# A change to a kernel

A Trainium2 kernel in raw Bass. Each change is traced through the code before it is run; then its result is given, and at the end why.

## The inputs

From the reference program:

~~~python
D_MODEL = 1024
BATCH = 1
SEQ = 512
DEPTH = 1
GRID_W = 64
CTX_LEN = 256
SSD_HEADS = 8
SSD_HEAD_DIM = 64
SSD_INNER = SSD_HEADS * SSD_HEAD_DIM
SSD_STATE = 64
SSD_GROUPS = 2
SSD_CONV = 5
SSD_XBC = SSD_INNER + 2 * SSD_GROUPS * SSD_STATE
SSD_COLS = SSD_INNER + SSD_XBC + 2 * SSD_HEADS
HG_HEADS = 4
HG_DK = 128
HG_DV = 128
HG_INNER = HG_HEADS * HG_DV
HG_COLS = 5 * HG_INNER
D_MIX = SSD_INNER + HG_INNER
IN_COLS = SSD_COLS + HG_COLS
CHUNK = 64
N_EXPERTS = 32
TOP_K = 4
D_FF = D_MODEL
SWIGLU_ALPHA = 1.702
SWIGLU_LIMIT = 7.0
MOE_BLOCK = 128
EPS = 1e-6
kernel_name = 'hybrid_ssd_hgrn2_moe_diffusion_block'
_drawn_inputs = setup_inputs
def setup_inputs(seed: int = 0) -> dict:
    key = jax.random.key(seed)
    ks = jax.random.split(key, 26)
    f32 = jnp.float32
    nrm = lambda k, shape, s: jax.random.normal(k, shape, f32) * s
    dt0 = jnp.exp(jax.random.uniform(ks[10], (DEPTH, 2, SSD_HEADS), f32, math.log(1e-3), math.log(1e-1)))
    return {
        'x': nrm(ks[0], (BATCH, SEQ, D_MODEL), 1.0),
        'c': nrm(ks[1], (BATCH, D_MODEL), 1.0),
        'ctx': nrm(ks[2], (BATCH, CTX_LEN, D_MODEL), 1.0),
        'c_ctx': nrm(ks[3], (D_MODEL,), 1.0),
        'ada_w': nrm(ks[4], (DEPTH, D_MODEL, 6 * D_MODEL), 0.5 * D_MODEL ** -0.5),
        'ada_b': nrm(ks[5], (DEPTH, 6 * D_MODEL), 0.02),
        'mix_pre_norm': 1.0 + nrm(ks[6], (DEPTH, D_MODEL), 0.02),
        'mix_post_norm': 1.0 + nrm(ks[7], (DEPTH, D_MODEL), 0.02),
        'w_in': nrm(ks[8], (DEPTH, D_MODEL, IN_COLS), D_MODEL ** -0.5),
        'w_out': nrm(ks[9], (DEPTH, D_MIX, D_MODEL), D_MIX ** -0.5),
        'ssd_conv_w': nrm(ks[11], (DEPTH, SSD_CONV, SSD_XBC), SSD_CONV ** -0.5),
        'ssd_conv_b': nrm(ks[12], (DEPTH, SSD_XBC), 0.02),
        'ssd_dt_bias': dt0 + jnp.log(-jnp.expm1(-dt0)),
        'ssd_a_log': jnp.log(jax.random.uniform(ks[13], (DEPTH, 2, SSD_HEADS), f32, 1.0, 16.0)),
        'ssd_d': 1.0 + nrm(ks[14], (DEPTH, SSD_HEADS), 0.1),
        'ssd_norm': 1.0 + nrm(ks[15], (DEPTH, SSD_INNER), 0.02),
        'hg_lb': 1.0 + nrm(ks[16], (DEPTH + 1, 2, HG_INNER), 0.1),
        'hg_norm': 1.0 + nrm(ks[17], (DEPTH, HG_INNER), 0.02),
        'ffn_pre_norm': 1.0 + nrm(ks[18], (DEPTH, D_MODEL), 0.02),
        'ffn_post_norm': 1.0 + nrm(ks[19], (DEPTH, D_MODEL), 0.02),
        'router_w': nrm(ks[20], (DEPTH, D_MODEL, N_EXPERTS), D_MODEL ** -0.5),
        'router_b': nrm(ks[21], (DEPTH, N_EXPERTS), 0.01),
        'moe_w1': nrm(ks[22], (DEPTH, N_EXPERTS, D_MODEL, 2 * D_FF), D_MODEL ** -0.5),
        'moe_b1': nrm(ks[23], (DEPTH, N_EXPERTS, 2 * D_FF), 0.02),
        'moe_w2': nrm(ks[24], (DEPTH, N_EXPERTS, D_FF, D_MODEL), D_FF ** -0.5),
        'moe_b2': nrm(ks[25], (DEPTH, N_EXPERTS, D_MODEL), 0.02),
    }
def setup_inputs(seed=0):
    import zlib
    import numpy as np
    out = dict(_drawn_inputs(seed))
    spreads = {}
    factors = {'ctx': 5.511,
     'c_ctx': 6.275,
     'mix_pre_norm': 2.938,
     'mix_post_norm': 3.113,
     'ssd_conv_b': 3.393,
     'ssd_norm': 4.904,
     'hg_lb': 8.0,
     'hg_norm': 5.884,
     'ffn_post_norm': 25.707,
     'router_b': 4.283,
     'moe_b1': 8.0,
     'moe_b2': 8.0,
     'ssd_d': 2.751}
    for name, (base, spread) in spreads.items():
        noise = np.random.default_rng([zlib.crc32(name.encode()), seed]).standard_normal(out[name].shape)
        drawn = base * np.exp(spread * noise) if base else spread * noise
        out[name] = __import__('jax').numpy.asarray(drawn.astype(out[name].dtype))
    for name, factor in factors.items():
        out[name] = (out[name] * factor).astype(out[name].dtype)
    return out
~~~

## The kernel

This version passes the check below. Parts that the changes do not touch are left out, as marked.

~~~python
from contextlib import ExitStack
import numpy as np
import concourse.bass as bass
from concourse import mybir
F32 = mybir.dt.float32
BF16 = mybir.dt.bfloat16
F16 = mybir.dt.float16
U32 = mybir.dt.uint32
ALU = mybir.AluOpType
ACT = mybir.ActivationFunctionType
AX = mybir.AxisListType.X
P = 128
D = 1024
KD = D // P
# ... lines 15 to 17 left out
NL, NCX = SEQ // P, CTX // P
NT = NL + NCX
# ... lines 20 to 23 left out
HH, HD = 4, 128
HIN = HH * HD
NE, TOPK, DFF = 32, 4, 1024
# ... lines 27 to 38 left out
CW = CONV - 4
CX0 = SEQ + 4
# ... lines 41 to 61 stand in the diff
CONVS = [4, 5, 0, 1, 2, 3]
BACK_G = [("g", t) for t in range(NL)]
BACK_Z = [("z", t) for t in range(NL)]
TAIL = [("ada", j) for j in range(4, 12)]
HDIRS = [[0], [0, 1], [0, 1], [1]]
HSUM = [0, 1, 3, 5, 6]
OUTS = [(n, t) for t in range(NL) for n in ("out0", "out1")]
UNITS = FIRST + HEAD + list(FILL.values()) + BACK1 + BACK_G + BACK_Z + OUTS
NU = {u: i for i, u in enumerate(UNITS)}
# ... lines 71 to 78 stand in the diff
CC, _o = {}, 0
for _n, _w in (("c", 16), ("mpre", 8), ("fpre", 8), ("cw", 30), ("cb", 6), ("adb", 48)):
# ... lines 81 to 100 left out
    m.append(np.eye(P, dtype=bool))
# ... lines 102 to 134 left out
def program(nc, x, ctx_in, cols, rows, w_ada, w_in, w_out, w_rt, w1, w2, bb, cf_in, cu_in, rc_in, out):
    with ExitStack() as es:
        sems = {}
        def sem(n):
            if n not in sems:
                sems[n] = es.enter_context(nc.semaphore(n))
            return sems[n]
# ... lines 142 to 145 left out
        ident, le, ge, gt, lt, ones, iota = [cf[:, i * P:(i + 1) * P] for i in range(7)]
# ... lines 147 to 157 left out
        so = sb("so", [P, 3, NL * HH])
        dts = sb("dts", [P, 5, NT, 16])
        ea = sb("ea", [P, 2, NL, HH])
# ... lines 161 to 164 left out
        arena = sb("arena", [P, ARENA])
# ... lines 166 to 171 left out
        def at(o, n, pat=None, **kw):
            v = arena[:, o:o + n]
            return v.rearrange(pat, **kw) if pat else v
        HT, W0, LA0, K0, CXR0 = take(KD * 768), take(8192), take(4096), take(4096), take(6 * CW)
        QV0, S0, T0, LB0, HN0 = take(5120), take(4096), take(5632), take(2048), take(4096)
# ... lines 177 to 180 left out
        la = at(LA0, 4096, "p (d c n) -> p d c n", d=2, c=NL)
        kk = at(K0, 4096, "p (d c n) -> p d c n", d=2, c=NL)
        lac = at(CXR0, 2048, "p (d c n) -> p d c n", d=2, c=NCX)
        kc = at(CXR0 + 2048, 2048, "p (d c n) -> p d c n", d=2, c=NCX)
        cv = at(CXR0, 6 * CW, "p (m n) -> p m n", m=6)
        qT = at(QV0, 2048, "p (h t) -> p h t", h=HH)
        vv = at(QV0 + 2048, 3072, "p (c n) -> p c n", c=NT)
        Gs = at(T0, 1024, "p (d h t) -> p d h t", d=2, h=HH)
        eG = at(T0 + 1024, 1024, "p (d h t) -> p d h t", d=2, h=HH)
        kT = at(T0 + 2048, 1024, "p (d h t) -> p d h t", d=2, h=HH)
        EE = at(T0 + 3072, 2048, "p (b w h t) -> p b w h t", b=2, w=2, h=HH)
        scr = at(T0 + 5120, 512, "p (h t) -> p h t", h=HH)
# ... lines 193 to 196 left out
        junk = at(T0 + 4096, 1024)
        lbraw = at(T0 + 2048, 2048)
        adaw = at(LA0, 16384, "p (l k n) -> p l k n", l=4, k=2)
        Wk = {r: at(o, 4096, "p (k n) -> p k n", k=2) for r, o in (("A", W0), ("B", W0 + 4096))}
        tk = at(T0 + 1024, 1024, "p (b n) -> p b n", b=2)
        dtT = at(T0 + 3072, NT * P)
        osb = la[:, 0]
        zz = at(LA0 + 2048, 2048, "p (c n) -> p c n", c=NL)
        gg = at(K0, 2048, "p (c n) -> p c n", c=NL)
        SS = at(K0 + 2048, 2048, "p (d c n) -> p d c n", d=2, c=NL)
        xs = at(S0, 3072, "p (t n) -> p t n", t=NT)
        Bt = at(S0 + 3072, 768, "p (t n) -> p t n", t=NT)
        vw = at(T0 + 1024, 1024, "p (b n) -> p b n", b=2)
        ES = at(T0, 2048, "p (b d h t) -> p b d h t", b=2, d=2, h=HH)
        ys = at(T0 + 2048, 1024, "p (b n) -> p b n", b=2)
        yt = at(T0 + 3072, 512)
        nidb, gtb, ltb = [at(S0 + 3904 + 64 * j, 64).bitcast(BF16) for j in range(3)]
        junk2 = at(T0 + 4608, 1024)
        mixT = at(QV0, 4096, "p (k t) -> p k t", k=KD)
        x1 = [at(o + 1024 * j, 1024) for o in (LA0, K0) for j in range(2)]
        x1n = [at(o, 1024) for o in (CXR0, CXR0 + 1024, 32768, 33792)]
# ... lines 218 to 225 stand in the diff
        HALVES = (3, 9)
        M0 = 40960
# ... lines 228 to 245 left out
        dg = at(CXR0, 2048, "p (c k t) -> p c k t", c=NL, k=TOPK)
# ... lines 247 to 254 left out
        rcv = {n: rc[:, s] for n, s in RC.items()}
# ... lines 256 to 275 left out
        M3 = at(T0 + 3456, NL * NE, "p (c e) -> p c e", c=NL)
        OH = at(T0 + 4000, NL * TOPK * NE, "p (c k e) -> p c k e", c=NL, k=TOPK)
        lg = at(T0 + 3584, NL * NE, "p (c e) -> p c e", c=NL)
        rt = at(T0 + 3712, KD * NE, "p (k e) -> p k e", k=KD)
        top = sb("top", [P, NL, 8])
        topi = sb("topi", [P, NL, 8], U32)
        topf = at(T0 + 3968, NL * 8, "p (c k) -> p c k", c=NL)
# ... lines 283 to 292 left out
        ps = [pall[:, b, :] for b in range(8)]
        xn_d = nc.dram_tensor("xn_d", (SEQ, D), F32, kind="Internal").ap()
        x1_d = nc.dram_tensor("x1_d", (SEQ, D), F32, kind="Internal").ap()
        yp_d = nc.dram_tensor("yp_d", (SEQ * TOPK, D), F32, kind="Internal").ap()
        g_d = nc.dram_tensor("g_d", (1, D), F32, kind="Internal").ap()
        ada_d = nc.dram_tensor("ada_d", (8, 512), F32, kind="Internal").ap()
        bp_d = nc.dram_tensor("bp_d", (3, NE, 3 * D), BF16, kind="Internal").ap()
# ... lines 300 to 307 left out
            def done(ins, s):
                ins.then_inc(sem(s), 1)
                n[s] = n.get(s, 0) + 1
                eng.wait_ge(sem(s), n[s])
# ... lines 312 to 314 left out
        def state(d, c):
            if c == (0, NL - 1)[d]:
                return vv[:, NL + d]
# ... lines 318 to 323 stand in the diff
        def _(sp):
            nc.sync.dma_start(cf[:], cf_in).then_inc(sem("consts_in"), 16)
# ... lines 326 to 329 left out
            def load(i):
                name, j = LOADS[i]
                for p in BEFORE[name, j] if i >= 4 else ():
                    sp.wait_ge(sem("unit_done"), LAST[p] + 1)
                if name == "ada":
                    b, l = j // 4, j % 4
                    src = w_ada[256 * l:256 * l + 256, 2048 * b:2048 * b + 2048]
                    to = adaw[:, l] if b == 0 else Wk[ROOM[name, j]]
                elif name == "out":
                    src = w_out[j]
                    to = W[ROOM[name, j]]
                else:
                    o, n = COL[name]
                    src = w_in[:, KD * o:KD * (o + n)]
                    to = W[ROOM[name, j]][:, :, 0:n]
                src = src.rearrange("(k p) n -> p k n", p=P) if name == "ada" else src.rearrange("p (k n) -> p k n", k=KD)
                nc.sync.dma_start(to, src).then_inc(sem(f"ada_in{i}" if i < 4 else f"w_in{ROOM[name, j]}"), 16)
                if LOADS[i - 2] in (("ada", 7), ("ada", 11)):
                    b = LOADS[i - 2][1] // 4 - 1
                    sp.wait_ge(sem("unit_read"), NU[LOADS[i - 2]] + 1)
                    for g in range(4):
                        nc.sync.dma_start(ada_d[4 * b + g:4 * b + g + 1, :], arow[32 * g:32 * g + 1, :]).then_inc(sem("ada_out"), 16)
            for b in range(NT // 2):
                load_x(b)
# ... lines 354 to 372 stand in the diff
            sp.wait_ge(sem("ada_out"), 16 * len(TAIL))
            nc.sync.dma_start(mf[:], ada_d.rearrange("a b -> (a b)")[D:3 * D].rearrange("(m p) -> p m", p=P),
                              allow_slow_non_contiguous=True).then_inc(sem("post_in"), 16)
            for h in range(2):
                nc.sync.dma_start(gw[:, h, :], ada_d.rearrange("a (q b) -> q (a b)", q=1)[:, 3 * D * h:3 * D * h + D].to_broadcast([P, D]))\
# ... lines 378 to 380 left out
            nc.sync.dma_start(pst, rows[:, o:o + 4096].rearrange("a (b n) -> a b n", b=4).to_broadcast([P, 4, D]))\
              .then_inc(sem("post_in"), 16)
            load(AT["out", 0])
            sp.wait_ge(sem("mix_turned"), NL)
            for j, o in enumerate((LA0, K0)):
# ... lines 386 to 394 left out
            def load_bias_heavy(e):
                nc.sync.dma_start(bpt[BIASH, :], bp_d[:, e, :].rearrange("r a n -> r (a n)")).then_inc(sem("biasH_in"), 16)
            def load_bias_light(e):
                nc.sync.dma_start(bpt[BIASL, :], bp_d[:, e, :].rearrange("r a n -> r (a n)")).then_inc(sem("biasL_in"), 16)
# ... lines 399 to 402 left out
            load(AT["out", 1])
            nc.sync.dma_start(rc, rc_in).then_inc(sem("rc_in"), 16)
            sp.wait_ge(sem("bias_stored"), 48)
            load_bias_heavy(FIRST_E)
            for c in range(NL):
# ... lines 408 to 411 left out
                if c == 2:
                    sp.wait_ge(sem("unit_done"), len(UNITS))
# ... lines 414 to 455 left out
            nc.sync.dma_start(gw2, g_d.to_broadcast([P, D])).then_inc(sem("res_in"), 16)
# ... lines 457 to 467 left out
        def _(pe):
            mm = nc.tensor.matmul
            tp = nc.tensor.transpose
            def unit(u):
                name, j = u
                i = AT[group(u)]
                if i < 4:
                    pe.wait_ge(sem(f"ada_in{i}"), 16)
                else:
                    pe.wait_ge(sem(f"w_in{ROOM[group(u)]}"), 16 * ROUND[group(u)])
# ... lines 478 to 481 left out
                elif FREED[u] >= 0:
                    pe.wait_ge(sem("unit_read"), FREED[u] + 1)
                if name == "ada":
                    l = j % 4
                    b = ps[BANK[u]]
                    w = adaw[:, l] if j < 4 else Wk[ROOM[u]]
# ... lines 488 to 495 left out
                w, b = W[ROOM[group(u)]], ps[BANK[u]]
# ... lines 497 to 503 left out
                if name == "ds":
                    pe.wait_ge(sem("unit_read"), NU["dt", 0] + 1)
                    for t in range(NT):
                        last = mm(b[:, t * 16:(t + 1) * 16], dtT[:, t * P:(t + 1) * P], quad[:, 16:32], start=True, stop=True)
# ... lines 508 to 514 stand in the diff
                        lhs = hT[:, k, a:a + P]
                        o, rhs = b, w[:, k, :]
# ... lines 517 to 520 left out
                    elif name in ("xl", "bl", "cl"):
                        a = dict(x=j * P, b=0, c=P)[name[0]]
                        o, lhs, rhs = b, w[:, k, a:a + P], hN[:, k, :]
                    elif name in ("xc", "bc"):
                        a = dict(x=j * P, b=0)[name[0]]
# ... lines 526 to 530 left out
            def ada_turn():
                pe.wait_ge(sem("unit_read"), 4)
                for m in range(4):
                    last = tp(ps[3][:, m * P:(m + 1) * P], arow[:, m * P:(m + 1) * P], ident)
                last.then_inc(sem("arow_turned"), 1)
            pe.wait_ge(sem("consts_in"), 32)
            def turn_x(t):
                pe.wait_ge(sem("x_normed"), t + 1)
                for h in range(2):
# ... lines 540 to 544 left out
                    for m in range(4):
                        last = tp(ps[5 + n % 2][:, m * P:(m + 1) * P], xt[:, t, (4 * h + m) * P:(4 * h + m + 1) * P], ident)
                    last.then_inc(sem("x_turned"), 1)
            for t in range(NT):
                turn_x(t)
            pe.wait_ge(sem("sc_ready"), 1)
# ... lines 551 to 557 stand in the diff
                pe.wait_ge(sem("la_ready"), c + 1)
                if c:
                    pe.wait_ge(sem("hu_read"), HSUM[c])
                for d in range(2):
                    for h in range(HH):
# ... lines 563 to 577 stand in the diff
                        pe.wait_ge(sem("level_read"), lv - 1)
                    for h in range(HH):
                        rhs = EE[:, lv % 2, 0, h, :] if L < 7 else qT[:, h, c * P:(c + 1) * P]
# ... lines 581 to 583 left out
                    if L == 0:
                        pe.wait_ge(sem("g_copied"), 2 * (c + 1))
# ... lines 586 to 591 stand in the diff
                        pe.wait_ge(sem("unit_read"), NU["v", c] + 1)
                        pe.wait_ge(sem("hkw"), HSUM[c + 1])
                        for d in HDIRS[c]:
                            for h in range(HH):
                                sl = slice(h * HD, (h + 1) * HD)
                                last = mm(ps[3 + d][:, sl], tk[:, d, sl], vv[:, c, sl], start=True, stop=True)
                            last.then_inc(sem("hu_done"), 1)
# ... lines 599 to 613 stand in the diff
                    pe.wait_ge(sem("hd_exp"), n)
                    far = 1 - t if t == d else None
# ... lines 616 to 620 left out
                    unit(back.pop(0))
                pe.wait_ge(sem("hkw"), n)
                for h in range(HH):
                    sl = slice(h * HD, (h + 1) * HD)
# ... lines 625 to 630 stand in the diff
            pe.wait_ge(sem("unit_read"), NU["ds", 0] + 1)
            for c in range(NL):
                if c >= 2:
                    pe.wait_ge(sem("o_sum"), c)
                for h in range(HH):
                    sl = slice(h * HD, (h + 1) * HD)
# ... lines 637 to 639 left out
            for u in back:
                unit(u)
# ... lines 642 to 653 left out
            for t in range(NT):
# ... lines 655 to 657 left out
                for m in range(5):
                    b = ps[3 + 2 * (t % 2)][:, m * P:(m + 1) * P] if m < 4 else ps[4 + 2 * (t % 2)][:, 0:P]
                    last = tp(b, cv[:, m, o:o + P], ident)
                last.then_inc(sem("xs_turned"), 1)
            def turn_out(n):
# ... lines 663 to 671 left out
                for m in range(4):
                    last = tp(ps[3][:, m * P:(m + 1) * P], src[:, m * P:(m + 1) * P], ident)
                last.then_inc(sem("mix_turned"), 1)
            back = BACK_G + BACK_Z[:2]
            pe.wait_ge(sem("xs_read"), NT)
            done = 0
            for n, (d, t) in enumerate(STEPS):
# ... lines 679 to 693 left out
                if t > 1 and back:
                    unit(back.pop(0))
# ... lines 696 to 1110 left out
        def _(act):
# ... lines 1112 to 1116 left out
            def read(u):
                name, j = u
                act.wait_ge(sem("unit_done"), NU[u] + 1)
                b = ps[BANK[u]]
                if name == "ada":
                    if j % 4 != 3:
                        if NU[u]:
                            act.wait_ge(sem("unit_read"), NU[u])
                        act.sem_inc(sem("unit_read"), 1)
                        return
                    if j > 3:
                        act.wait_ge(sem("arow_turned"), 1)
                    if j > 7:
                        act.wait_ge(sem("ada_out"), 16 * 4)
                    i = A(arow[:], b, ACT.Copy)
                elif name in ("ff", "fb"):
                    d = int(name == "fb")
                    i = A(kk[:, d, j, :] if j < NL else kc[:, d, j - NL, :], b, ACT.Sigmoid)
                elif name == "q":
                    i = A(qT[:, j, :], b, ACT.Silu)
                elif name == "v":
                    i = A(vv[:, j, :], b, ACT.Copy)
                elif name in ("xl", "bl", "cl", "xc", "bc"):
                    m = dict(x=j, b=4, c=5)[name[0]]
                    if CONVS.index(m) >= 2:
                        act.wait_ge(sem("conv_done"), CONVS.index(m) - 1)
                    else:
                        act.wait_ge(sem("raw_zeroed"), 1)
                    i = A(raw[:, m % 2, 2:2 + SEQ], b, ACT.Copy) if name[1] == "l" else \
                        A(raw[:, m % 2, 6 + SEQ:6 + SEQ + CTX], b[:, 0:CTX], ACT.Copy)
                elif name == "dt":
                    A(dtT[:, CTX:NT * P], b, ACT.Copy)
                    i = A(dtT[:, 0:CTX], ps[6][:, 0:CTX], ACT.Copy)
                elif name == "ds":
                    i = A(dts[:, 0].rearrange("p t n -> p (t n)"), b[:, 0:NT * 16], ACT.Copy)
                elif name == "g":
                    i = A(gg[:, j, :], b, ACT.Silu)
                else:
                    i = A(zz[:, j, :], b, ACT.Silu)
                i.then_inc(sem("unit_read"), 1)
# ... lines 1157 to 1177 left out
            for l in range(4):
                read(("ada", l))
            act.wait_ge(sem("mod_ready"), 2)
            act.wait_ge(sem("h_read"), 2 * NT)
            for k in range(KD):
                last = A(hN[:, k, :], hN[:, k, :], ACT.Identity, bias=mcol[:, k, 0:1], scale=Am[:, k, 0:1])
# ... lines 1184 to 1190 stand in the diff
                A(la[:, :, c, :], la[:, :, c, :], ACT.Ln).then_inc(sem("la_ready"), 1)
            def sums(c):
                if c:
                    act.wait_ge(sem("e_sub"), 7 * c)
                for d in range(2):
                    act.wait_ge(sem("g_done"), 2 * c + d + 1)
                    A(Gs[:, d].rearrange("p h t -> p (h t)"), ps[3 + d], ACT.Copy).then_inc(sem("g_copied"), 1)
            def level(c, L):
# ... lines 1199 to 1217 stand in the diff
                        act.wait_ge(sem("heq"), 2 * (c + 1))
                        for d in HDIRS[c]:
                            act.wait_ge(sem("hd_done"), HSUM[c] + HDIRS[c].index(d) + 1)
                            A(tk[:, d, :], ps[3 + d], ACT.Exp).then_inc(sem("hd_exp"), 1)
                    if L == 3 and c + 1 < NL:
                        log_decay(c + 1)
                    if L == 4:
                        for d in HDIRS[c]:
                            act.wait_ge(sem("hu_done"), HSUM[c] + HDIRS[c].index(d) + 1)
                            A(kk[:, d, c, :], ps[3 + d], ACT.Copy).then_inc(sem("hu_read"), 1)
# ... lines 1228 to 1238 stand in the diff
                    act.wait_ge(sem("hkw"), n - 1)
                act.wait_ge(sem("hd_done"), n + 1)
                A(tk[:, n % 2, :], ps[3], ACT.Exp).then_inc(sem("hd_exp"), 1)
                n += 1
                read(back.pop(0))
# ... lines 1244 to 1251 left out
            for m in range(4):
                while back[0] != ("xl", m):
                    read(back.pop(0))
                read(back.pop(0))
                read(back.pop(0))
                smooth(m)
            read(back.pop(0))
# ... lines 1259 to 1270 left out
            for c in range(NL):
                for h in range(HH):
                    sl = slice(h * HD, (h + 1) * HD)
                    done(A(junk2[:, sl], osb[:, c, sl], ACT.Square, accum_out=so[:, 0, c * HH + h:c * HH + h + 1]), "o_sq")
            act.wait_ge(sem("o_ms"), 1)
            A(so[:, 2], so[:, 1], ACT.Sqrt).then_inc(sem("o_rt"), 1)
            for u in BACK_G + BACK_Z[:2]:
                read(u)
# ... lines 1279 to 1295 left out
            def square_rows(c):
                for h in range(2):
                    u = (f"out{h}", c)
                    act.wait_ge(sem("unit_done"), NU[u] + 1)
                    last = A(junk2[:, 512 * h:512 * h + 512], ps[BANK[u]], ACT.Square, accum_out=so[:, 0, 2 * c + h:2 * c + h + 1])
                done(last, "r_sq")
                act.wait_ge(sem("r_ms"), NT + 2 * c + 1)
                A(ss[:, 2, c:c + 1], ss[:, 1, c:c + 1], ACT.Sqrt, scale=1.0 / D).then_inc(sem("r_rt"), 1)
# ... lines 1304 to 1439 left out
            for c in range(NL):
                act.wait_ge(sem("f_sum"), c + 1)
                A(junk3[:, 512:D], fo[:, c, 512:D], ACT.Square, accum_out=ss[:, 0, 4 + c:5 + c])
# ... lines 1443 to 1445 left out
                A(ss[:, 2, c:c + 1], ss[:, 1, c:c + 1], ACT.Sqrt, scale=1.0 / D).then_inc(sem("r_rt"), 1)
        @block.vector
        def _(v):
            tt, ts, stt, cp = nc.vector.tensor_tensor, nc.vector.tensor_scalar, nc.vector.scalar_tensor_tensor, nc.vector.tensor_copy
            done = chained(v)
            def mean(s, col, width, count):
                v.wait_ge(sem(f"{s}_sq"), count)
                done(ts(ss[:, 1, col], ss[:, 0, col], 1.0 / width, EPS, ALU.mult, ALU.add), f"{s}_ms")
# ... lines 1454 to 1457 left out
            def norm_x(t):
                mean("r", slice(t, t + 1), D, t + 1)
                done(ts(xt[:, t, :], xt[:, t, :], ss[:, 1, t:t + 1], None, ALU.mult), "x_normed")
            def store_x(t):
                for h in range(2):
# ... lines 1463 to 1465 left out
                    done(cp(to, ps[5 + (2 * t + h) % 2].rearrange("p (k t) -> p k t", k=4)), "h_read")
# ... lines 1467 to 1478 left out
            for k in range(KD):
                for s, o in ((1, hT[:, k, 0:CTX]), (0, hT[:, k, CTX:CTX + SEQ])):
                    last = ts(o, o, Am[:, k, s:s + 1], mcol[:, k, s:s + 1], ALU.mult, ALU.add)
                last.then_inc(sem("h_mod"), 1)
            v.wait_ge(sem("rows_in"), 16)
            done(tt(lbraw[:, 0:1024], lbraw[:, 0:1024], lbraw[:, 1024:2048], ALU.subtract), "mod_ready")
# ... lines 1485 to 1499 stand in the diff
                kd, ld = (kk[:, d, j], la[:, d, j]) if j < NL else (kc[:, d, j - NL], lac[:, d, j - NL])
# ... lines 1501 to 1512 stand in the diff
            def conv(m):
                cw, cb = colv[:, CC["cw"]], colv[:, CC["cb"]]
                r = raw[:, m % 2]
                done(ts(cv[:, m, :], r[:, 0:CW], cw[:, 5 * m:5 * m + 1], cb[:, m:m + 1], ALU.mult, ALU.add), "v_chain")
# ... lines 1517 to 1519 left out
            for c in range(NL):
# ... lines 1521 to 1524 left out
                def subtract(L, lv):
                    s = LEVELS[L]
# ... lines 1527 to 1532 left out
                    sh = list(gfl.shape)
                    mf, mb = gfl[:, :, s - 1:s].to_broadcast(sh), gbr[:, :, 0:1].to_broadcast(sh)
                    tt(qr, gfr, mf, ALU.subtract)
                    tt(ql, gbl, mb, ALU.subtract)
                    tt(kl, mf, gfl, ALU.subtract)
                    tt(kr, mb, gbr, ALU.subtract).then_inc(sem("e_sub"), 1)
                def multiply(L, lv):
                    s = LEVELS[L]
                    v.wait_ge(sem("e_exp"), 7 * c + L + 1)
                    kl, kr = halves(EE[:, lv % 2, 1], s)
                    fl, _ = halves(kT[:, 0], s)
                    _, br = halves(kT[:, 1], s)
                    tt(EE[:, lv % 2, 0], EE[:, lv % 2, 0], qT[:, :, cs], ALU.mult)
                    tt(kl, kl, fl, ALU.mult)
                    tt(kr, kr, br, ALU.mult).then_inc(sem("level_ready"), 1)
                def keep(L, lv):
                    v.wait_ge(sem("level_done"), lv + 1)
                    src = ps[5 + lv % 2].rearrange("p (h t) -> p h t", h=HH)
                    if L == 0:
                        ins = cp(scr, src)
                    else:
                        ins = nc.vector.copy_predicated(scr, cu[:, L - 1, :].unsqueeze(1).to_broadcast([P, HH, P]), src)
                    done(ins, "level_read")
                v.wait_ge(sem("g_copied"), 2 * (c + 1))
                subtract(0, lv)
                if c:
# ... lines 1559 to 1565 stand in the diff
                    if L < 7:
                        multiply(L, lv)
                    else:
                        v.wait_ge(sem("level_done"), lv - 1)
                        tt(EE[:, lv % 2, 1], kT[:, 0], kT[:, 1], ALU.add).then_inc(sem("level_ready"), 1)
                    if L == 1 and c:
                        v.wait_ge(sem("ho_done"), c)
                    if L:
                        keep(L - 1, lv - 1)
                    if L == 1:
                        v.wait_ge(sem("hd_done"), HSUM[c + 1])
                        for d in range(2):
                            v.wait_ge(sem("g_read"), 2 * c + d + 1)
                            cp(ea[:, d, c, :], eG[:, d, :, (P - 1, 0)[d]])
                            tt(la[:, d, c, :].rearrange("p (h t) -> p h t", h=HH), eG[:, d], qT[:, :, cs], ALU.mult).then_inc(sem("heq"), 1)
                    if L == 3:
                        for d in HDIRS[c]:
# ... lines 1583 to 1589 stand in the diff
            keep(7, lv - 1)
            done(v.memset(raw, 0.0), "raw_zeroed")
            ts(nidb, ident, -2.0 ** 100, None, ALU.mult)
            cp(gtb, gt)
            done(cp(ltb, lt), "v_chain")
# ... lines 1595 to 1601 left out
            v.wait_ge(sem("unit_read"), NU["ds", 0] + 1)
            done(tt(r0, r0, row["dtb"].unsqueeze(1).to_broadcast([P, NT, 16]), ALU.add), "v_chain")
            done(stt(t3, r0, -1.0, r0, ALU.mult, ALU.max), "dt_ready")
            done(ts(dt_, r0, 0.0, None, ALU.max), "v_chain")
            v.wait_ge(sem("hctx_done"), 2)
            for d in range(2):
                last = cp(vv[:, NL + d], ps[4 + d])
            done(last, "v_chain")
            v.wait_ge(sem("hu_read"), HSUM[NL])
            for j in range(NL - 1):
                for d, c in ((0, j), (1, NL - 1 - j)):
                    for h in range(HH):
                        sl = slice(h * HD, (h + 1) * HD)
                        last = stt(kk[:, d, c, sl], state(d, c)[:, sl], ea[:, d, c, h:h + 1], kk[:, d, c, sl], ALU.mult, ALU.add)
# ... lines 1616 to 1619 left out
            for j, m in enumerate(CONVS):
                v.wait_ge(sem("unit_read"), NU[{4: ("bc", 0), 5: ("cl", 0)}.get(m, ("xc", m))] + 1)
                conv(m)
                if j == 1:
# ... lines 1624 to 1626 left out
                    done(ts(r0, dt_, 1e-37, None, ALU.max), "dt_ready")
            for t in range(NT):
                v.wait_ge(sem("xs_turned"), t + 1)
                cp(xs[:, t, :], ps[3 + 2 * (t % 2)])
                done(cp(Bt[:, t, :], ps[4 + 2 * (t % 2)][:, 0:P]), "xs_read")
# ... lines 1632 to 1634 left out
            done(tt(tot[:, 1], r0[:, NCX:], tot[:, 1], ALU.subtract), "dt_ready")
# ... lines 1636 to 1638 left out
            def weigh(n):
# ... lines 1640 to 1642 left out
                done(tt(split(vw[:, n % 2]), split(xs[:, t]), heads(wt[:, t, 8 * d:8 * d + 8]), ALU.mult), "svw")
            def norm_o():
                v.wait_ge(sem("o_sq"), NL * HH)
                done(ts(so[:, 1], so[:, 0], 1.0 / HD, EPS, ALU.mult, ALU.add), "o_ms")
                v.wait_ge(sem("o_rt"), 1)
                done(nc.vector.reciprocal(so[:, 1], so[:, 2]), "v_chain")
            def finish_o(c):
                for h in range(HH):
                    sl = slice(h * HD, (h + 1) * HD)
                    last = stt(osb[:, c, sl], osb[:, c, sl], so[:, 1, c * HH + h:c * HH + h + 1], row["hnorm"][:, sl], ALU.mult, ALU.mult)
                done(last, "v_chain")
                v.wait_ge(sem("unit_read"), NU["g", c] + 1)
                done(tt(osb[:, c], osb[:, c], gg[:, c], ALU.mult), "mix_ready")
            def store_out(n):
                k, c = MIXES[n]
                v.wait_ge(sem("mix_turned"), n + 1)
                if k == "y":
                    last = cp(mixT[:, 0:4, c * P:(c + 1) * P], ps[3].rearrange("p (m t) -> p m t", m=4))
                else:
                    for m in range(4):
                        last = cp(perm(mixT[:, 4 + m, :], c), ps[3][:, m * P:(m + 1) * P].rearrange("p (g r) -> p g r", r=ROWS))
# ... lines 1664 to 1711 left out
            def finish_y(c):
# ... lines 1713 to 1715 left out
                v.wait_ge(sem("unit_read"), NU["z", c] + 1)
# ... lines 1717 to 1841 left out
            done(nc.vector.tensor_reduce(order, cmp, AX, ALU.add), "v_chain")
            done(ts(cm3, rcv["edges"][0:NE], order, None, ALU.is_gt), "v_chain")
            done(nc.vector.tensor_reduce(hvn, cm3, AX, ALU.add), "v_chain")
# ... lines 1845 to 1874 left out
            def swiglu(b, w, n, by=1):
# ... lines 1876 to 1878 left out
                ts(g3, u[:, :, :, 0], LIMIT, None, ALU.min).then_inc(sem("glu_ready"), by)
                ts(l3, u[:, :, :, 1], LIMIT, -LIMIT, ALU.min, ALU.max).then_inc(sem("u_read"), by)
# ... lines 1881 to 1889 left out
            done(nc.vector.tensor_reduce(gsum[:].rearrange("p c a -> p (c a)"), gate[:], AX, ALU.add), "v_chain")
            done(nc.vector.reciprocal(gsum[:], gsum[:]), "v_chain")
            done(tt(gate[:], gate[:], gsum[:].to_broadcast([P, NL, TOPK]), ALU.mult), "v_chain")
            def keep_slots(n, to, ix):
                v.wait_ge(sem("heavy_moved"), n(1, 1))
                v.wait_ge(sem("idx_ready"), n(2, 1))
                cp(to, ix).then_inc(sem("sp_ready"), 1)
                v.wait_ge(sem("sp_ready"), n(2, 1))
            def do_light(n, small, next_small, more=True):
                v.wait_ge(sem("light_moved"), n(1, 1))
                v.wait_ge(sem("idx_ready"), n(2, 2))
                cp(spL[:], ixL[:, 1:2]).then_inc(sem("sp_ready"), 1)
# ... lines 1902 to 1989 left out
        def _(pool):
# ... lines 1991 to 2020 left out
            def move_second(n, small, next_small):
# ... lines 2022 to 2029 left out
                scatter(g, spL[:, 0:1], yv[:, 0:D // g]).then_inc(sem("light_out"), 16)
# ... lines 2031 to 2086 left out
~~~

## The check

Each version is built for the chip and then run in the instruction-level simulator with its race detector on. The run must end, and the outputs must be finite and agree with the reference within bounds. A version can fail by a data race, a semaphore race, a deadlock, NaN or inf, wrong values, a read of memory that it has not written, or a refusal by the build. The simulator fills memory that was never written with NaN and refuses most reads of bytes that still belong to an earlier tile.

## Change 1, to the kernel above

~~~diff
--- before.py
+++ after.py
@@ -41,21 +41,22 @@
 COL = dict(z=(0, SIN), xs=(SIN, SIN), bcd=(2 * SIN, XBC - SIN + 2 * SH),
            q=(SSD_COLS, HIN), ff=(SSD_COLS + HIN, HIN), fb=(SSD_COLS + 2 * HIN, HIN),
            v=(SSD_COLS + 3 * HIN, HIN), g=(SSD_COLS + 4 * HIN, HIN))
-LOADS = [("ada", j) for j in range(4)] + [("q", 0), ("ff", 0), ("fb", 0), ("v", 0), ("ada", 4), ("bcd", 0), ("xs", 0)] + \
+LOADS = [("ada", j) for j in range(4)] + [("ff", 0), ("fb", 0), ("q", 0), ("v", 0), ("ada", 4), ("bcd", 0), ("xs", 0)] + \
         [("ada", j) for j in range(5, 12)] + [("g", 0), ("z", 0), ("out", 0), ("out", 1)]
 AT = {n: i for i, n in enumerate(LOADS)}
-ROOM = dict(zip(LOADS[4:], "ABCAACB" + "A" * 7 + "ABAB"))
+ROOM = dict(zip(LOADS[4:], "BCAAACB" + "A" * 7 + "ABAB"))
 ROUND = {u: 1 + sum(ROOM[p] == ROOM[u] for p in LOADS[4:AT[u]]) for u in LOADS[4:]}
 BEFORE = {u: [p for p in LOADS[4:AT[u]] if ROOM[p] == ROOM[u]][-1:] for u in LOADS[4:]}
 FIRST = [("ada", j) for j in range(4)]
-HEAD = [("q", h) for h in range(HH)] + [("ff", 0), ("fb", 0)]
+HEAD = [("ff", 0), ("fb", 0), ("q", 0), ("q", 1), ("q", 2), ("q", 3), ("ff", 1)]
+END = 7
 FILL = {(c, L): u for c, us in enumerate((
-    (("ff", 1), ("fb", 1), ("v", 0), None, ("v", 1)),
-    (("ff", 2), ("fb", 2), ("v", 2), None, ("v", 3)),
-    (("ff", 3), ("fb", 3), ("v", 4), None, ("v", 5)),
-    (("fb", 4), ("fb", 5), ("ff", 4), ("ff", 5), ("ada", 4), None, ("ada", 5)))) for L, u in enumerate(us) if u}
-FREAD = {0: 1, 1: 1, 2: 3, 3: 3, 4: 5, 6: 7}
-FDONE = {0: 2, 1: 2, 2: 4, 3: 4}
+    {0: ("fb", 1), 2: ("v", 0), 4: ("v", 1), END: ("ff", 2)},
+    {0: ("fb", 2), 2: ("v", 2), 4: ("v", 3), END: ("ff", 3)},
+    {0: ("fb", 3), 2: ("v", 4), 4: ("v", 5), END: ("fb", 4)},
+    {0: ("fb", 5), 2: ("ff", 4), 3: ("ada", 4), 4: ("ff", 5), END: ("ada", 5)})) for L, u in us.items()}
+FREAD = {0: 1, 2: 3, 3: 4, 4: 5}
+FDONE = {0: 2, 2: 4, 4: 6}
 BACK1 = [("dt", 0), ("bl", 0), ("ds", 0), ("ada", 6), ("bc", 0), ("cl", 0), ("ada", 7)]
 for _m in range(4):
     BACK1 += [("xl", _m), ("xc", _m), ("ada", 8 + _m)]
@@ -71,8 +72,7 @@
 def group(u):
     n = {"xl": "xs", "xc": "xs", "bl": "bcd", "bc": "bcd", "cl": "bcd", "dt": "bcd", "ds": "bcd"}.get(u[0], u[0])
     return u if n == "ada" else ("out", int(n[3])) if n.startswith("out") else (n, 0)
-TWO = range(NU["fb", 4], len(UNITS))
-BANK = {u: 2 * (j > 3) if n == "ada" else i % 2 if i in TWO else i % 3 for u, i in NU.items() for n, j in (u,)}
+BANK = {u: 2 * (j > 3) if n == "ada" else i % 2 for u, i in NU.items() for n, j in (u,)}
 FREED = {u: max((i for w, i in NU.items() if BANK[w] == BANK[u] and i < NU[u] - (u[1] % 4 if u[0] == "ada" else 0)), default=-1)
          for u in UNITS}
 LAST = {group(u): NU[u] for u in UNITS}
@@ -218,8 +218,8 @@
         Pmf = at(34816, NL * P, "p (c t) -> p c t", c=NL)
         pst = at(HT, 4096, "p (a n) -> p a n", a=4)
         hxT = at(QV0 + 4096, 1024, "p (k t) -> p k t", k=KD)
-        bsrc = at(LA0, 3072)
-        bparts = at(T0, 4608).bitcast(BF16).rearrange("p (r n) -> p r n", r=3)
+        bsrc = at(CXR0, D)[0:3 * NE]
+        bparts = at(CXR0 + D, 1536).bitcast(BF16)[0:3 * NE].rearrange("p (r n) -> p r n", r=3)
         ROOMS = [4096 * r for r in range(4)] + [16384, 20480, 32768, 36864, 24576, 28672]
         room = [at(o, 4096, "p (k n) -> p k n", k=4) for o in ROOMS]
         wr = [r[:, 2 * j:2 * j + 2, :] for r in room for j in range(2)]
@@ -318,6 +318,7 @@
             return kk[:, d, c - 1 + 2 * d]
         def pair(i, base=0):
             return lambda a, b: a * i + (a * base + b)
+        KEYS = (2, 7)
         SMALLS = [i < N_SMALL for i in range(N_HEAVY)] + [False]
         block = es.enter_context(nc.Block())
         @block.sync
@@ -354,19 +355,20 @@
             for i in range(4):
                 load(i)
             o = RR["snorm"]
-            load(AT["q", 0])
             load(AT["ff", 0])
             sp.wait_ge(sem("x_turned"), 2 * NT)
             nc.sync.dma_start(lbraw, rows[:, 0:2048].to_broadcast([P, 2048])).then_inc(sem("rows_in"), 16)
             load(AT["fb", 0])
+            load(AT["q", 0])
             nc.sync.dma_start(cu[:], cu_in.rearrange("p (m t) -> p m t", m=7)).then_inc(sem("post_in"), 16)
             nc.sync.dma_start(rowv[:], rows[:, o:o + NSM].to_broadcast([P, NSM])).then_inc(sem("post_in"), 16)
             sp.wait_ge(sem("unit_done"), 4)
-            nc.sync.dma_start(bsrc[0:NE, :], bb).then_inc(sem("bias_src"), 16)
+            nc.sync.dma_start(bsrc, bb.rearrange("e (j n) -> (e j) n", j=3)).then_inc(sem("bias_src"), 16)
+            load(AT["v", 0])
             sp.wait_ge(sem("bias_split"), 5)
             for r in range(3):
-                nc.sync.dma_start(bp_d[r], bparts[0:NE, r, :]).then_inc(sem("bias_stored"), 16)
-            for i in range(AT["v", 0], AT["z", 0] + 1):
+                nc.sync.dma_start(bp_d[r].rearrange("e (j n) -> (e j) n", j=3), bparts[:, r, :]).then_inc(sem("bias_stored"), 16)
+            for i in range(AT["ada", 4], AT["z", 0] + 1):
                 load(i)
             sp.wait_ge(sem("unit_done"), NU[BACK_G[-1]] + 1)
             sp.wait_ge(sem("conv_done"), len(CONVS))
@@ -508,7 +510,7 @@
                     last.then_inc(sem("unit_done"), 1)
                     return
                 for k in range(KD):
-                    if u == ("q", 0):
+                    if u == HEAD[0]:
                         pe.wait_ge(sem("h_mod"), k + 1)
                     if name in ("ff", "fb", "v", "g"):
                         a = CTX + j * P if j < NL else (j - NL) * P
@@ -551,7 +553,7 @@
             for l in range(4):
                 unit(("ada", l))
             ada_turn()
-            for u in HEAD:
+            for u in HEAD[:4]:
                 unit(u)
             lv = 0
             def sums(c):
@@ -563,15 +565,20 @@
                         sl = slice(h * HD, (h + 1) * HD)
                         last = mm(ps[3 + d][:, sl], la[:, d, c, sl], (le, ge)[d], start=True, stop=True)
                     last.then_inc(sem("g_done"), 1)
-            sums(0)
-            for c in range(NL):
+            def turn_keys(c):
                 if c:
-                    pe.wait_ge(sem("level_read"), 8 * c)
+                    pe.wait_ge(sem("kt_read"), 2 * c)
+                if c >= 2:
+                    pe.wait_ge(sem("ho_read"), c - 1)
                 for d in range(2):
                     for h in range(HH):
-                        last = tp(ps[5 + d][:, h * P:(h + 1) * P], kk[:, d, c, h * HD:(h + 1) * HD], ident)
+                        last = tp(ps[KEYS[d]][:, h * P:(h + 1) * P], kk[:, d, c, h * HD:(h + 1) * HD], ident)
                     last.then_inc(sem("kt_done"), 1)
-                pe.wait_ge(sem("kt_read"), 2 * (c + 1))
+            sums(0)
+            turn_keys(0)
+            for u in HEAD[4:]:
+                unit(u)
+            for c in range(NL):
                 for L in range(8):
                     pe.wait_ge(sem("level_ready"), lv + 1)
                     if lv >= 2:
@@ -586,6 +593,8 @@
                         pe.wait_ge(sem("g_read"), 2 * (c + 1))
                         for d in HDIRS[c]:
                             mm(ps[3 + d], (gt, lt)[d], la[:, d, c, :], start=True, stop=True).then_inc(sem("hd_done"), 1)
+                    if L == 6 and c + 1 < NL:
+                        turn_keys(c + 1)
                     if (c, L) in FILL:
                         unit(FILL[c, L])
                     if L == 3:
@@ -599,15 +608,18 @@
                     if L == 5 and c + 1 < NL:
                         sums(c + 1)
                 pe.wait_ge(sem("level_read"), lv)
+                if c + 1 < NL:
+                    pe.wait_ge(sem("kt_read"), 2 * (c + 2))
                 if c:
                     pe.wait_ge(sem("ho_read"), c)
                 for h in range(HH):
                     sl = slice(h * HD, (h + 1) * HD)
                     last = mm(ps[7][:, sl], scr[:, h, :], vv[:, c, sl], start=True, stop=True)
                 last.then_inc(sem("ho_done"), 1)
+            back = list(BACK1)
+            unit(back.pop(0))
             pe.wait_ge(sem("la_ready"), NL + 1)
             pe.wait_ge(sem("hu_read"), HSUM[NL])
-            back = list(BACK1)
             n = HSUM[NL]
             for d in range(2):
                 for t in range(NCX):
@@ -625,6 +637,7 @@
                     for t in range(NCX):
                         last = mm(ps[4 + d][:, sl], kc[:, d, t, sl], vv[:, NL + t, sl], start=t == 0, stop=t == NCX - 1)
                 last.then_inc(sem("hctx_done"), 1)
+            unit(back.pop(0))
             unit(back.pop(0))
             pe.wait_ge(sem("o_sum"), 1)
             pe.wait_ge(sem("ho_read"), NL)
@@ -1184,7 +1197,7 @@
             last.then_inc(sem("hn_mod"), 1)
             act.wait_ge(sem("mod_ready"), 3)
             A(lbr.rearrange("p d n -> p (d n)"), lbraw[:, 0:1024], ACT.Sigmoid).then_inc(sem("sc_ready"), 1)
-            for u in HEAD:
+            for u in HEAD[:3]:
                 read(u)
             def log_decay(c):
                 act.wait_ge(sem("f_ready"), 2 * (c + 1))
@@ -1199,19 +1212,24 @@
                 act.wait_ge(sem("e_sub"), 7 * c + L + 1)
                 e = EE[:, (8 * c + L) % 2].rearrange("p w h t -> p (w h t)")
                 A(e, e, ACT.Exp).then_inc(sem("e_exp"), 1)
-            log_decay(0)
-            act.wait_ge(sem("bias_stored"), 48)
-            sums(0)
-            level(0, 0)
-            for c in range(NL):
+            def grow(c):
                 if c:
                     act.wait_ge(sem("hu_done"), HSUM[c])
                 for d in range(2):
                     A(eG[:, d].rearrange("p h t -> p (h t)"), ps[3 + d], ACT.Exp).then_inc(sem("g_read"), 1)
+            log_decay(0)
+            read(HEAD[3])
+            sums(0)
+            grow(0)
+            for u in HEAD[4:6]:
+                read(u)
+            level(0, 0)
+            read(HEAD[6])
+            for c in range(NL):
                 for L in range(8):
                     if L + 1 < 7:
                         level(c, L + 1)
-                    for f in range(7):
+                    for f in FREAD:
                         if (c, f) in FILL and FREAD[f] == L:
                             read(FILL[c, f])
                     if L == 2:
@@ -1228,11 +1246,14 @@
                 if c + 1 < NL:
                     sums(c + 1)
                     level(c + 1, 0)
+                    grow(c + 1)
+                read(FILL[c, END])
                 act.wait_ge(sem("ho_done"), c + 1)
                 A(vv[:, c, :], ps[7], ACT.Copy).then_inc(sem("ho_read"), 1)
             act.wait_ge(sem("f_ready"), 2 * NT)
             A(lac, lac, ACT.Ln).then_inc(sem("la_ready"), 1)
             back = list(BACK1)
+            read(back.pop(0))
             n = HSUM[NL]
             for m in range(2 * NCX):
                 if m >= 2:
@@ -1485,15 +1506,13 @@
             v.wait_ge(sem("sc_ready"), 2)
             done(ts(oml, lbr, -1.0, 1.0, ALU.mult, ALU.add), "v_chain")
             def split_bias(n):
-                b, r = bsrc[0:NE, :], n // 2
+                b, r = bsrc, n // 2
                 if n == 0:
                     v.wait_ge(sem("bias_src"), 16)
                 if n % 2 == 0:
-                    done(cp(bparts[0:NE, r, :], b), "bias_split")
+                    done(cp(bparts[:, r, :], b), "bias_split")
                 else:
-                    done(tt(b, b, bparts[0:NE, r, :], ALU.subtract), "bias_split")
-            for n in range(5):
-                split_bias(n)
+                    done(tt(b, b, bparts[:, r, :], ALU.subtract), "bias_split")
             def forget(u):
                 d, j = int(u[0] == "fb"), u[1]
                 v.wait_ge(sem("unit_read"), NU[u] + 1)
@@ -1501,12 +1520,13 @@
                 done(tt(ld, kd, oml[:, d], ALU.mult), "v_chain")
                 done(tt(ld, ld, lbr[:, d], ALU.add), "v_chain")
                 done(ts(kd, ld, -1.0, 1.0, ALU.mult, ALU.add), "f_ready")
-            for u in HEAD:
-                if u[0] == "q":
-                    v.wait_ge(sem("unit_read"), NU[u] + 1)
-                    done(ts(qT[:, u[1]], qT[:, u[1]], HD ** -0.5, None, ALU.mult), "v_chain")
-                else:
-                    forget(u)
+            forget(HEAD[0])
+            forget(HEAD[1])
+            for n in range(5):
+                split_bias(n)
+            for u in HEAD[2:6]:
+                v.wait_ge(sem("unit_read"), NU[u] + 1)
+                done(ts(qT[:, u[1]], qT[:, u[1]], HD ** -0.5, None, ALU.mult), "v_chain")
             v.wait_ge(sem("post_in"), 32)
             done(nc.vector.tensor_reduce(quad[:], ident.rearrange("p (g j) -> p j g", g=4), AX, ALU.add), "v_chain")
             lv = 0
@@ -1559,7 +1579,7 @@
                     keep(7, lv - 1)
                 for d in range(2):
                     v.wait_ge(sem("kt_done"), 2 * c + d + 1)
-                    done(cp(kT[:, d].rearrange("p h t -> p (h t)"), ps[5 + d]), "kt_read")
+                    done(cp(kT[:, d].rearrange("p h t -> p (h t)"), ps[KEYS[d]]), "kt_read")
                 for L in range(8):
                     if L + 1 < 7:
                         subtract(L + 1, lv + 1)
@@ -1583,7 +1603,9 @@
                             n = HSUM[c] + HDIRS[c].index(d)
                             v.wait_ge(sem("hd_exp"), n + 1)
                             tt(tk[:, d], tk[:, d], kk[:, d, c], ALU.mult).then_inc(sem("hkw"), 1)
-                    for f in range(4):
+                    if L == 1 and (HEAD[6] if c == 0 else FILL[c - 1, END])[0] != "ada":
+                        forget(HEAD[6] if c == 0 else FILL[c - 1, END])
+                    for f in FDONE:
                         if (c, f) in FILL and FDONE[f] == L and FILL[c, f][0] != "v":
                             forget(FILL[c, f])
                     lv += 1
~~~

### Trace

1. The hunks, in order.
   - Tables: `LOADS` becomes ff, fb, q, v. `ROOM` becomes "BCAAACB". `HEAD` gains ("ff", 1), `FILL` gains slot `END` = 7, and `FREAD`/`FDONE` change.
   - `BANK`: units alternate banks 0 and 1; ada 4 and up keep bank 2.
   - Bias: `bsrc` moves from LA0 to CXR0 on 96 partitions. `bparts` moves from T0 to CXR0+1024.
   - `KEYS = (2, 7)`: key transposes leave banks 5 and 6.
   - sync: load order, bias DMAs reshaped, v loaded before the bias store.
   - PE: `h_mod` wait on `HEAD[0]`, `HEAD` split, `turn_keys(c + 1)` at L 6, a `kt_read` wait before the ho matmul, two extra `BACK1` pops.
   - ACT: `grow`, reads rearranged, and the wait on `bias_stored` removed.
   - vector: bias split after two forgets, `KEYS` copies, forget of END units at L 1.

2. Does issue order match `NU`? FIRST is 0..3, then ff0 4, fb0 5, q0..q3 6..9, ff1 10, fb1 11, v0 12, v1 13, ff2 14. PE issues `HEAD[:4]`, then `HEAD[4:]`, then fills at L 0, 2, 4, 7. ACT reads `HEAD[:3]`, `HEAD[3]`, `HEAD[4:6]`, `HEAD[6]`, then fills at L 1, 3, 5 and END after the loop. The orders agree. At c=3: fb5, ff4, ada4, ff5, ada5; `FREAD` gives L 1, 3, 4, 5, END. The unit total before `BACK1` stays 4+24.

3. Banks: can PE wait for ever on `FREED`? q0 (bank 0) needs ff0 read; q2 needs q0, read in `HEAD[:3]`; q3 needs q1, read after `log_decay(0)`; ff1 needs q2, read after `grow(0)`; ff2 needs v0, read at L 3. ada5 is no longer adjacent to ada4, so it waits for ada4's increment, which ACT gives at L 4. No cycle.

4. Forget counts. `log_decay(c)` waits `f_ready` 2(c+1). The head gives 2; ff1 at L 1 and fb1 at L 2 give 4 before ACT's L 3 wait can block anything circularly. c=1 gives 6, c=2 gives 8. At c=3: fb4 at L 1, fb5 at L 2, ff4 at L 4, ff5 at L 6 give 12 = 2·NT. This closes.

5. Do `KEYS` banks collide? `turn_keys(1)` at c=0 L 6 waits `kt_read` 2, and bank 7 has no earlier ho. `turn_keys(2)` waits `kt_read` 4 and `ho_read` 1; `turn_keys(3)` waits 6 and 2. The ho matmul into bank 7 waits `kt_read` 2(c+2), so the next chunk's keys have left. Bank 2 is next used by ada4 at c=3, after PE has waited `kt_read` 8 at the end of c=2. PSUM is ordered.

6. Does the new `kt_read` wait hang? The vector engine reaches that copy after `g_copied` of c+1, `subtract(0)` and `keep(7)`. `g_copied` needs PE's sums at L 5 and ACT's `sums(c+1)`. The `ho_done` wait stands at L 1, after the copy. No cycle in the printed lines.

7. Does `grow(c+1)` spoil `eG`, which shares T0+1024 with `tk`? It waits `hu_done` HSUM[c+1], so the last matmul reading `tk` is finished, and the readers of `eG` precede that through `heq`. It reads banks 3 and 4 after `g_done`; PE's next write there waits `g_read`. Ordered.

8. Early dt: it writes bank 6 and ACT writes `dtT` at T0+3072, over `EE`. PE has waited `level_read` 32 before the last ho, so both users of bank 6 and `EE` are done. ds waits dt's read. It closes.

9. Loads: v goes to room A after `unit_done` 10 (q3). PE reaches q3 without needing the bias split, so sync advances. bcd into C waits fb5; xs into B waits ff5; ada5 follows in A. No cycle.

10. New bias addresses. `bsrc` is CXR0..+1024 and lies inside `adaw`, which ends at LA0+16384; `unit_done` 4 before its DMA covers that. `bparts` is CXR0+1024..+2560: 1536 words, 3072 bf16, shaped 3×1024 on 96 partitions. Shapes agree with bp_d viewed as (32·3, 1024).

11. Who next writes those bytes? `lac = at(CXR0, 2048, ...)` and `kc = at(CXR0 + 2048, 2048, ...)`, each d×c×512. `lac[:, 1, 0]` is CXR0+1024..+1536, inside `bparts`; `kc[:, 0, 0]` is +2048..+2560, also inside. The writer of `lac[1, 0]` is `forget(("fb", 4))`, run at c=3 L 1: `tt(ld, kd, oml...)`. The writer of `kc[0, 0]` is ACT's read of ff4.

12. Is that write ordered after the three DMAs that read `bparts` into `bp_d`? They are issued after `bias_split` 5 and increment `bias_stored`. The old ACT line `act.wait_ge(sem("bias_stored"), 48)` is removed, and none replaces it. The remaining printed wait on it is sync's, just before `load_bias_heavy(FIRST_E)`, far after the `lac` and `kc` writes. The vector engine waits on `unit_read` of fb4, which leads back to PE, the fb weights loaded before the stores, and ACT; none leads through a completed store.

13. Could a later sync load order it? ada4 is issued after the stores, but the Trainium skill's DMA page states that completion is not FIFO per issuing engine and that only the full semaphore count shows a transfer finished. fb4 moreover comes before ada4's first use. Sync's own progress shows issue only. Lines 1521 to 1524 in the vector loop are left out; they are unchanged, and the earlier layout needed no such wait there, since ACT's wait covered T0.

14. Forecast: counts, banks and unit order hold. The fault met is the unordered write of `lac`/`kc` over `bparts` while a store may still read it. The stores would finish long before in time, so values would likely be right, but a detector that follows semaphores should report a data race.

Verdict before the run: it fails with a data race (chance of passing: 24 in 100).

### Result

The version failed with a data race.

~~~text
RaceCondition: Single-core race (core 0)
WRITE(arena) without proper synchronization with prior op READ(arena) that updates bias_stored to 16, but this WRITE only waited on bias_stored >= 0. The prior op is SDMA packets on HWDGE queue of SP (qSPDynamicHW) engines 0,1,2,3,4,5,6,7,8,9,10,11,12,13,14,15 (#17 on engine 0).
Prior Instruction I-73 :  SP DMACopy wait:S[bias_split]>=5 out=[dt.bfloat16@bp_d_set:[[1024, 96], [1, 1024]]] in=[dt.bfloat16@arena_set+47104:[[96304, 96], [1, 1024]]] queue=qSPDynamicHW mode=Copy oob_is_err=True cce_op=AluOpType.bypass single_packet=False ant_dge_precooked=True  update:S[bias_stored]+=16
Current Instruction I-5321 : DVE TensorTensor wait:S[unit_read]>=23 out=[dt.float32@arena_set+23552:[[48152, 128], [1, 512]]] in=[dt.float32@arena_set+25600:[[48152, 128], [1, 512]], dt.float32@arena_set+43544:[[48152, 128], [1, 512]]] op=AluOpType.mult  update:S[v_chain]++1
~~~

## Trying a fix

Step 12 found this fault: I-73 is a `bp_d` store whose read counts on `bias_stored`, and I-5321, with `unit_read` >= 23, is the `lac[:, 1, 0]` write for ("fb", 4). ACT must wait for 48 before that unit's read, which also covers `kc`.

~~~diff
--- before.py
+++ after.py
@@ -1248,4 +1248,6 @@
                     level(c + 1, 0)
                     grow(c + 1)
+                if FILL[c, END] == ("fb", 4):
+                    act.wait_ge(sem("bias_stored"), 48)
                 read(FILL[c, END])
                 act.wait_ge(sem("ho_done"), c + 1)
~~~

The increment of `unit_read` to 23 now follows all three stores, so the vector writes for fb4, fb5 and ff4 and ACT's later `kc` write are ordered. The stores need only `unit_done` 10 and five splits, both far before the end of c=2, so no cycle appears. The remaining risk is a later fault hidden by this one, in the early dt or the left-out context loop; the printed counts there agree. Chance of passing: 85 in 100.

The patched version passed the check.

The run confirms that the wait orders the writes; the patched version was not run on a chip. It cures the fault and gives up a little freedom: ACT may not read fb4 before all three stores finish. "ACT must wait" is too strong: a vector wait before `forget(FILL[c - 1, END])` would also order the bytes, since ACT's ff4 read follows `e_sub` 26, given after that forget.

## Why change 1 failed

The deciding rule is on the Trainium skill's DMA page: only the full completion count shows that a transfer has finished. Before the change `bparts` lay at T0, and ACT's wait for 48 stood ahead of `sums(0)`, whose `Gs` is the tile at T0. The patched version puts that wait ahead of the first later write over the new address. A chip has the same unordered overwrite, so a late store could send wrong bias rows to `bp_d`; a chip was not run.

The trace in hindsight. The trace's forecast was right, by the right cause; steps 11 and 12 decided it and hold. Step 11's list is short by one tile: `lac[:, 1, 1]`, at CXR0+1536..+2048, written for ("fb", 5), also lies inside `bparts`, and the same wait covers it. Step 13 leans on left-out vector lines; the message's `bias_stored >= 0` settles that no wait there ordered the write. Its first reason is too weak by itself, because the stores only read `bparts`: within one ring a later packet's write comes after an earlier packet's read, so the full count of a later load that uses all the rings of the stores could order those reads. Its second reason decides: fb4, and also fb5 and ff4, come before ada4's first use, so nothing waits on that load in time. Step 14's "The stores would finish long before in time" was not tested. The other doubts (banks, unit order, counts, loads) agree with the pass of the patched version, which adds only the one wait.

To carry over. When a change moves a DMA source buffer or removes the wait on that DMA's completion, look up every later tile over the bytes and trace whether its first writer waits, directly or through other engines, on the full completion count of that DMA, or on that of a later DMA whose writes follow its reads in every ring it used.
